# A change to a kernel

A Trainium2 kernel in raw Bass. Each change is traced through the code before it is run; then its result is given, and at the end why.

## The inputs

From the reference program:

~~~python
D_MODEL = 1024
BATCH = 1
SEQ = 512
DEPTH = 2
DA_HEADS = 4
DA_QK_DIM = 64
DA_V_DIM = 2 * DA_QK_DIM
DA_QK_WIDTH = DA_HEADS * 2 * DA_QK_DIM
DA_WIDTH = DA_HEADS * DA_V_DIM
ROPE_THETA = 500000.0
ROT_DIM = DA_QK_DIM // 4
Q_BLOCK = 128
HG_HEADS = 4
HG_K_DIM = 128
HG_V_DIM = 128
HG_K_WIDTH = HG_HEADS * HG_K_DIM
HG_V_WIDTH = HG_HEADS * HG_V_DIM
HG_CHUNK = 64
FFN_HIDDEN = -(-8 * D_MODEL // (3 * 256)) * 256
NORM_EPS = 1e-6
IN_SIZES = (DA_QK_WIDTH, DA_QK_WIDTH, DA_WIDTH,
            HG_K_WIDTH, HG_K_WIDTH, HG_K_WIDTH, HG_V_WIDTH, HG_V_WIDTH,
            D_MODEL, D_MODEL)
IN_WIDTH = sum(IN_SIZES)
DEPTH_2 = 1
N_Q_HEADS = 8
N_KV_HEADS = 2
HEAD_DIM = 64
Q_GROUP = N_Q_HEADS // N_KV_HEADS
ATTN_WIDTH = N_Q_HEADS * HEAD_DIM
KV_WIDTH = N_KV_HEADS * HEAD_DIM
WINDOW = 128
BLOCK = 128
N_BUCKETS = 32
MAX_DISTANCE = 128
NEG_INF = -1e30
SSM_WIDTH = D_MODEL // 2
SSM_GROUP = 16
SSM_GROUPS = SSM_WIDTH // SSM_GROUP
SSM_STATE = 64
DT_MIN = 1e-3
def setup_inputs(seed=0):
    out = dict(first_inputs(seed))
    for name, value in second_inputs(seed + 1).items():
        if name != "x":
            out[name + "_2"] = value
    return out
def setup_inputs(seed=0):
    import zlib
    import numpy as np
    out = dict(_drawn_inputs(seed))
    spreads = {}
    factors = {'da_norm': 3.727,
     'hg_norm': 6.02,
     'ffn_norm': 2.699,
     'sinks_2': 8.0,
     'lam_re_2': 64.0,
     'b_re_2': 3.062,
     'b_im_2': 3.071,
     'c_re_2': 3.086,
     'c_im_2': 3.091}
    for name, (base, spread) in spreads.items():
        noise = np.random.default_rng([zlib.crc32(name.encode()), seed]).standard_normal(out[name].shape)
        drawn = base * np.exp(spread * noise) if base else spread * noise
        out[name] = __import__('jax').numpy.asarray(drawn.astype(out[name].dtype))
    for name, factor in factors.items():
        out[name] = (out[name] * factor).astype(out[name].dtype)
    return out
~~~

## The kernel

This version passes the check below. Parts that the changes do not touch are left out, as marked.

~~~python
import math
from contextlib import ExitStack
import numpy as np
import concourse.bass as bass
from concourse import mybir
F32 = mybir.dt.float32
F32R = mybir.dt.float32r
I32 = mybir.dt.int32
U8 = mybir.dt.uint8
ALU = mybir.AluOpType
ACT = mybir.ActivationFunctionType
AX = mybir.AxisListType
ds = bass.ds
P = 128
D = 1024
S = 512
KD = D // P
TB = S // P
DEPTH = 2
HEADS = 4
BW = HEADS * P
FT = -(-8 * D // (3 * 256)) * 2
EPS = 1e-6
UC = 256
UNIT = KD * UC
C_AQ, C_AK, C_AV, C_BQ, C_BFF, C_BFB, C_BI, C_BG, C_GA, C_GB = (
    0, 512, 1024, 1536, 2048, 2560, 3072, 3584, 4096, 5120)
WIN_RUNS = [(C_BFF, 2), (C_BQ, 1), (C_BI, 1), (C_AQ, 3), (C_GA, 4), (C_BG, 1)]
U_BFF, U_BQ, U_BI, U_ATT, U_GATES, U_BG, U_WA, U_WB, U_WO, U_GU, U_DN, U_LAYER = (
    0, 2, 3, 4, 7, 11, 12, 13, 14, 16, 27, 33)
J_WA, J_WB, J_WO, J_GU, J_DN, J_LAYER = 12, 14, 16, 18, 29, 31
QH, KVH, HD = 8, 2, 64
D_FF = 4 * D
GROUPS, GC, NS = 32, 16, 64
PAIRS = GROUPS // 2
CT = 8
CH = S // CT
NEG = -1e30
U_SECOND = 27
C2_Q, C2_K, C2_V, C2_U, C2_GA, C2_GB = 0, 512, 640, 768, 1280, 2304
TWO_PI = 2 * math.pi
PI_HI = 6.28125
PI_MID = float(np.float32(np.floor((TWO_PI - PI_HI) * 2**21) / 2**21))
PI_LO = float(np.float32(TWO_PI - PI_HI - PI_MID))
GELU = 2 * math.sqrt(2 / math.pi)
ROUND = 1.5 * 2**23
PI_MAX = 3.1415925
R_ATTN, R_FFN, R_DA, R_HG, R_LB, R_FINAL, R_PRE2, R_POST2, R_MPRE2, R_ALL = (
    0, 16, 32, 40, 48, 64, 72, 80, 88, 96)
L_NEXT, L_FFN, L_DA, L_HG, L_LB, L_OMLB, L_NLAM, L_ALL = 0, 8, 16, 20, 24, 32, 40, 41
KB = 1024
class Signal:
    def __init__(self, sem, per_layer=0, credit=0):
        self.sem, self.per, self.credit = sem, per_layer, credit
    def at(self, layer, k):
        return layer * self.per + (k + self.credit)
def step(m, s, k):
    return m + (s + k) // 2, (s + k) % 2
def lam_init(layer):
    return 0.8 - 0.6 * math.exp(-0.3 * layer)
def t5_bucket(d, buckets=32, most=128):
    exact = buckets // 2
    if d < exact:
        return d
    f = np.float32(np.log(np.float32(d) / np.float32(exact))) / np.float32(math.log(most / exact))
    return min(exact + int(np.float32(f) * np.float32(buckets - exact)), buckets - 1)
def build_kernel(nc, io):
    with ExitStack() as ctx:
        build_in(nc, io, ctx)
def build_in(nc, io, ctx):
    def sb(name, shape, dt=F32):
        return ctx.enter_context(nc.sbuf_tensor(name, shape, dt))
    def sem(name, per_layer=0, credit=0):
        return Signal(ctx.enter_context(nc.semaphore(name)), per_layer, credit)
    xT = sb("xT", [P, KD, S])
    h_hi_at = nc.sbuf_base
    h_hi = sb("h_hi", [P, KD, S], F32R)
    h_lo_at = nc.sbuf_base
    h_lo = sb("h_lo", [P, KD, S], F32R)
    raw = sb("raw", [P, 2, UNIT])
    w_hi = sb("w_hi", [P, 2, UNIT], F32R)
    w_lo = sb("w_lo", [P, 2, UNIT], F32R)
    ARENA = 107 * KB
# ... lines 84 to 89 left out
    par = sb("par", [P, R_ALL])
# ... lines 91 to 106 left out
    st2 = sb("st2", [P, 6, 4])
    def at(name, kb, shape, dt=F32):
        n = 4 * int(np.prod(shape[1:])) if dt != U8 else int(np.prod(shape[1:]))
        assert kb * KB + n <= ARENA, name
        return nc.alloc_sbuf_tensor_at(name, shape, dt, offset=base + int(kb * KB))
    rms = at("rms", 104, [P, S])
    sq = at("sq", 88, [P, 6, S])
# ... lines 114 to 121 left out
    par_rows = at("par_rows", 16, [R_ALL, P])
# ... lines 123 to 128 left out
    QQ = at("QQ", 0, [P, 4, HEADS, S])
# ... lines 130 to 175 left out
    U = at("U", 60, [P, GROUPS, CH])
# ... lines 177 to 210 left out
    t5_dram = nc.dram_tensor("t5_dram", (QH, 3 * P), F32, kind="Internal").ap()
    psG = ctx.enter_context(nc.psum_tensor("psG", [P, 4, S], F32))
    psH = ctx.enter_context(nc.psum_tensor("psH", [P, 4, S], F32))
    DNORMS = 2
    NT = 2 * KD + HEADS
    raw_in = [sem("raw_in0"), sem("raw_in1")]
    hi_done = sem("hi_done")
    lo_done = sem("lo_done", credit=2)
# ... lines 219 to 221 left out
    ld_par, ld_misc = sem("ld_par"), sem("ld_misc")
    consts = sem("consts")
    setup = sem("setup")
    setup_pe = sem("setup_pe")
    setup_act = sem("setup_act")
    x_tr = sem("x_tr")
    x_cp = sem("x_cp")
# ... lines 229 to 238 left out
    n_hi = sem("n_hi", NT)
    n_lo = sem("n_lo", NT)
# ... lines 241 to 278 left out
    block = ctx.enter_context(nc.Block())
    def w_src(m, s, src, eng):
        eng.wait_ge(lo_done.sem, m * 2 + (s + 1))
        k, c = src.shape[1], src.shape[2]
        dst = raw[:, s, 0:k * c].rearrange("p (k c) -> p k c", k=k)
        for half in (slice(0, 64), slice(64, P)):
            eng.dma_start(dst[half], src[half]).then_inc(raw_in[s].sem, 16)
    def split_hi(act, m, s):
        act.wait_ge(raw_in[s].sem, m * 32 + 32)
        act.wait_ge(tick.sem, m * 4 + (2 * s + 2))
        act.copy(w_hi[:, s, :], raw[:, s, :]).then_inc(hi_done.sem, 1)
    def T(m, s, half):
        return m * 4 + (2 * s + 1 + half + tick.credit)
    def triple(pe, out, a_hi, a_lo, b_hi, b_lo, first, last):
        pe.matmul(out, a_hi, b_hi, start=first, stop=False)
        pe.matmul(out, a_hi, b_lo, start=False, stop=False)
        return pe.matmul(out, a_lo, b_hi, start=False, stop=last)
    def unit_ready(pe, m, s):
        pe.wait_ge(lo_done.sem, m * 2 + (s + 1 + lo_done.credit))
    def bank_ready(pe, jm, b):
        pe.wait_ge(psum_free[b].sem, jm + 1)
    def pe_feature(pe, m, s, jm, b, x_hi, x_lo, k_wait=None, tiles=(0, 1), by_tile=False):
        if 0 in tiles:
            unit_ready(pe, m, s)
            bank_ready(pe, jm, b)
        wh = w_hi[:, s, :].rearrange("p (k c) -> p k c", k=KD)
        wl = w_lo[:, s, :].rearrange("p (k c) -> p k c", k=KD)
        if by_tile:
            for k in range(KD):
                k_wait(k)
                for j in tiles:
                    c = slice(j * P, (j + 1) * P)
                    mm = triple(pe, psG[:, 2 * b + j, :], wh[:, k, c], wl[:, k, c], x_hi[:, k, :], x_lo[:, k, :],
                                k == 0, k == KD - 1)
                    if k == KD - 1:
                        mm.then_inc(tick.sem, 1)
            return
        for j in tiles:
            for k in range(KD):
                if k_wait is not None and j == 0:
                    k_wait(k)
                c = slice(j * P, (j + 1) * P)
                mm = triple(pe, psG[:, 2 * b + j, :], wh[:, k, c], wl[:, k, c], x_hi[:, k, :], x_lo[:, k, :],
                            k == 0, k == KD - 1)
            mm.then_inc(tick.sem, 1)
    def pe_token(pe, m, s, jm, halves=(0, 1)):
# ... lines 325 to 352 left out
    def slot(pair, buf):
        at_pair = 1 if pair == 3 and buf.shape[1] == 6 else pair
        return slice(2 * at_pair, 2 * at_pair + 2)
    def square_pair(act, layer, i, pair, src, buf):
        two = slice(2 * pair, 2 * pair + 2)
        if pair == 3 and buf.shape[1] == 6:
            act.wait_ge(d_early.sem, d_early.at(layer, i + 1))
        act.activation(buf[:, slot(pair, buf), :], src[:, two, :], ACT.Square).then_inc(d_sq.sem, 1)
    def fold(dve, layer, i, pair, buf):
        dve.wait_ge(d_sq.sem, d_sq.at(layer, 4 * i + pair + 1))
        mm = dve.tensor_tensor(buf[:, 0:2, :], buf[:, 0:2, :], buf[:, slot(pair, buf), :], ALU.add)
        if pair == 1:
            mm.then_inc(d_early.sem, 1)
        dve.drain()
        if pair == 3:
            dve.tensor_tensor(buf[:, 0, :], buf[:, 0, :], buf[:, 1, :], ALU.add).then_inc(d_fold.sem, 1)
    def weigh(dve, pair):
# ... lines 370 to 380 left out
        if pair == 3:
            mm.then_inc(d_fold.sem, 1)
    def sum_pe(pe, layer, i, buf, bank=0):
        pe.wait_ge(d_fold.sem, d_fold.at(layer, i + 1))
        pe.matmul(psH[:, bank, :], ones[:, 0:1].broadcast_to([P, P]), buf[:, 0, :], start=True, stop=True)\
          .then_inc(d_ss.sem, 1)
    def rms_act(act, layer, i):
        act.wait_ge(d_ss.sem, d_ss.at(layer, i + 1))
        act.activation(rms[:, :], psH[:, 0, :], ACT.Sqrt, scale=1.0 / D, bias=eps_ap).then_inc(d_sd.sem, 1)
    def inverse_rms(dve, layer, i):
        dve.wait_ge(d_sd.sem, d_sd.at(layer, i + 1))
        dve.reciprocal(rms[:, :], rms[:, :])
        dve.drain()
    def gained_hi(act, layer, t0, k, src, gain):
        act.activation(h_hi[:, k, :], src[:, k, :], ACT.Copy, scale=gain[:, k:k + 1]).then_inc(n_hi.sem, 1)
    def gained_lo(dve, layer, t0, k, src, gain):
        dve.wait_ge(n_hi.sem, n_hi.at(layer, t0 + k + 1))
        dve.scalar_tensor_tensor(out=h_lo[:, k, :], in0=src[:, k, :], scalar=gain[:, k:k + 1],
                                 in1=h_hi[:, k, :].bitcast(F32), op0=ALU.mult, op1=ALU.subtract)\
           .then_inc(n_lo.sem, 1)
    def columns_pe(pe, row, cut, at_col):
        for t in range(TB):
            mm = pe.matmul(psH[:, 1, at_col + 2 * t:at_col + 2 * t + 2], cut(row[0:1, :], t), ones[0:1, 0:2],
                           start=True, stop=True)
        return mm
    def in_order(row, t):
        return row[:, t * P:(t + 1) * P]
    def in_fours(row, t):
        return row.rearrange("p (m i) -> p i m", i=4)[:, t]
    def columns_copy(act, dst, at_col):
        return act.copy(dst[:, :], psH[:, 1, at_col:at_col + 2 * TB].rearrange("p (t two) -> p t two", two=2)[:, :, 0])
    def split_act(act, layer, tmp, hi, n):
        for k in range(n):
            act.wait_ge(n_tmp.sem, n_tmp.at(layer, k + 1))
            act.copy(hi(k), tmp[:, k, :]).then_inc(n_hi.sem, 1)
    def split_dve(dve, layer, t0, src, tmp, gain, scale, hi, lo, n):
        for k in range(n + 1):
            if k < n:
                dve.scalar_tensor_tensor(out=tmp[:, k, :], in0=src[:, k, :], scalar=gain[:, k:k + 1],
                                         in1=scale(k), op0=ALU.mult, op1=ALU.mult).then_inc(n_tmp.sem, 1)
            if k > 0:
                dve.wait_ge(n_hi.sem, n_hi.at(layer, t0 + k))
                dve.tensor_tensor(lo(k - 1), tmp[:, k - 1, :], hi(k - 1).bitcast(F32), ALU.subtract)\
                   .then_inc(n_lo.sem, 1)
    def heads_act(act, layer):
        act.activation(sq_a[:, :, :], oa[:, :, :], ACT.Square)
        act.activation(sq_b[:, :, :], ob[:, :, :], ACT.Square).then_inc(n_sq.sem, 1)
        act.wait_ge(n_ss.sem, n_ss.at(layer, 1))
        act.activation(hrm[0:2 * HEADS, :], psH[0:2 * HEADS, 0, :], ACT.Sqrt, scale=1.0 / P,
                       bias=eps_ap[0:2 * HEADS, :]).then_inc(n_sd.sem, 1)
    def heads_sum_pe(pe, layer):
        pe.wait_ge(n_sq.sem, n_sq.at(layer, 1))
        for n in range(2 * HEADS):
            mm = pe.matmul(psH[0:2 * HEADS, 0, :], one_hot[:, 2 * HEADS - n:4 * HEADS - n],
                           (sq_a, sq_b)[n // HEADS][:, n % HEADS, :], start=n == 0, stop=n == 2 * HEADS - 1)
        mm.then_inc(n_ss.sem, 1)
    def heads_inverse(dve, layer):
        dve.wait_ge(n_sd.sem, n_sd.at(layer, 1))
        dve.reciprocal(hrm[0:2 * HEADS, :], hrm[0:2 * HEADS, :])
        dve.drain()
        dve.tensor_copy(hr_parts[0:2 * HEADS, :], hrm[0:2 * HEADS, :])
        dve.drain()
        dve.tensor_tensor(hr_parts[32:32 + 2 * HEADS, :], hrm[0:2 * HEADS, :], hr_parts[0:2 * HEADS, :].bitcast(F32),
                          ALU.subtract).then_inc(n_rs.sem, 1)
    PARTS = 32 + 2 * HEADS
    def heads_spread_pe(pe, layer, b):
        if b == 0:
            pe.wait_ge(n_rs.sem, n_rs.at(layer, 1))
        else:
            pe.wait_ge(n_tmp.sem, n_tmp.at(layer, HEADS))
        for a in range(HEADS):
            n = b * HEADS + a
            mm = pe.matmul(psH[:, a, :], two_hot[0:PARTS, n:n + 1].broadcast_to([PARTS, P]), hr_parts[0:PARTS, :],
                           start=True, stop=True)
        mm.then_inc(n_rb.sem, 1)
    eps_ap = small[:, 48:49]
    T_ATTN, T_DA, T_FFN = 0, KD, KD + HEADS
    def halves(x, h):
        return x[:, :, :].rearrange("p a (n two i) -> p (a n) two i", two=2, i=h)
    def totals(level):
        n = HEADS * S >> level
        t = Tx if level % 2 == 0 else Ty
        return t[:, :, 0:n]
    ALL_PAIRS = DEPTH * U_LAYER + U_SECOND
# ... lines 465 to 488 left out
    def level_mix(act, layer, lv):
        if lv == 1:
            act.wait_ge(lev_mm.sem, lev_mm.at(layer, 1))
        else:
            act.wait_ge(lev_k.sem, lev_k.at(layer, lv - 1))
            act.wait_ge(lev_mm.sem, lev_mm.at(layer, lv))
        i = 1 << (lv - 1)
        act.copy(halves(k_mix, i)[:, :, 0, :], halves(Kf, i)[:, :, 0, :])
        act.copy(halves(k_mix, i)[:, :, 1, :], halves(Kb, i)[:, :, 1, :]).then_inc(mix_cp.sem, 1)
    def mixed_q(a, blk, i):
        both = QQ[:, 0, a, blk * P:(blk + 1) * P]
        return bass.AP(both.tensor, both.offset,
                       [[both.ap[0][0], P], [2 * i, P // (2 * i)], [2 * HEADS * S + i, 2], [1, i]])
# ... lines 502 to 515 left out
    def level_copy(dve, layer, lv):
        if lv:
            dve.memset(small[:, 63:64], 0.0)
        for a in range(HEADS):
            if lv == 0:
                mm = dve.tensor_copy(s_diag[:, a, :], psH[:, a, :])
            else:
                m = masks[:, lv - 1:lv, :].broadcast_to([P, TB, P])
                mm = dve.copy_predicated(s_diag[:, a, :].rearrange("p (b t) -> p b t", b=TB), m,
                                         psH[:, a, :].rearrange("p (b t) -> p b t", b=TB))
        mm.then_inc(lev_cp.sem, 1)
        dve.wait_ge(lev_cp.sem, lev_cp.at(layer, lv + 1))
    def blk(x, a, j):
        return x[:, a, j * P:(j + 1) * P]
    def mate_pe(pe, layer):
        pe.wait_ge(lev_up.sem, lev_up.at(layer, 9))
        pe.wait_ge(lev_cp.sem, lev_cp.at(layer, 8))
        for a in range(HEADS):
            for s in range(TB):
                k, q = (Kf, Qf) if s % 2 == 0 else (Kb, Qb)
                mm = pe.matmul(psH[:, a, s * P:(s + 1) * P], blk(k, a, s), blk(q, a, s ^ 1), start=True, stop=True)
        mm.then_inc(lev_mm.sem, 1)
# ... lines 538 to 583 left out
    def qk_pe(pe, layer):
        for n, x in enumerate((a_q, a_k)):
            pe.wait_ge(rope_d.sem, rope_d.at(layer, n + 1))
            for a in range(HEADS):
                i = n * HEADS + a
                if not n and a >= 2:
                    pe.wait_ge(av_cp.sem, av_cp.at(layer, a + 1))
                if n:
                    pe.wait_ge(qk_cp.sem, qk_cp.at(layer, i - 3))
                for t in range(TB):
                    mm = pe.transpose(psH[:, a, t * P:(t + 1) * P], x[:, t, a * P:(a + 1) * P], ident[:, :])
                mm.then_inc(qk_tr.sem, 1)
    def qk_act(act, layer):
        for i in range(2 * HEADS):
            act.wait_ge(qk_tr.sem, qk_tr.at(layer, i + 1))
            if i < HEADS:
                act.activation(qT[:, i, :], psH[:, i, :], ACT.Copy, scale=64 ** -0.5).then_inc(qk_cp.sem, 1)
            else:
                act.copy(kT[:, i - HEADS, :], psH[:, i - HEADS, :]).then_inc(qk_cp.sem, 1)
    STEPS = HEADS * TB
    def attention_pe(pe, layer):
        um, jm = layer * U_LAYER, layer * J_LAYER
# ... lines 606 to 695 left out
    def reduce_angle(dve, out, ang, k, cosine):
# ... lines 697 to 707 left out
            dve.tensor_scalar(out, out, math.pi / 2, None, ALU.add)
            dve.drain()
        return dve.tensor_scalar(out, out, PI_MAX, -PI_MAX, ALU.min, ALU.max)
    def setup_pool(pool):
        pool.sem_inc(lo_done.sem, lo_done.credit)
        pool.memset(ident[:, :], 0.0).then_inc(consts.sem, 1)
        pool.memset(ones[:, :], 1.0).then_inc(consts.sem, 1)
        pool.memset(small[:, 48:49], EPS).then_inc(consts.sem, 1)
        pool.iota(iota_s[:, :], [[0, P]], base=0, channel_multiplier=1).then_inc(consts.sem, 1)
        pool.iota(iota_t[:, :], [[1, P]], base=0, channel_multiplier=0).then_inc(consts.sem, 1)
        pool.wait_ge(consts.sem, 5)
        pool.affine_select(out=ident[:, :], in_=ident[:, :], compare_op=ALU.not_equal, fill=1.0, base=0,
                           pattern=[[-1, P]], channel_multiplier=1).then_inc(consts.sem, 1)
    def first_weights(s):
        return io["w_in"][0, :, C_BFF + UC * s:C_BFF + UC * (s + 1)].rearrange("(k p) c -> p k c", p=P)
    def setup_sync(sp):
        rows = [(R_ATTN, io["attn_norm"].rearrange("l (k p) -> (l k) p", p=P)),
                (R_FFN, io["ffn_norm"].rearrange("l (k p) -> (l k) p", p=P)),
                (R_DA, io["da_norm"].rearrange("l (k p) -> (l k) p", p=P)),
                (R_HG, io["hg_norm"].rearrange("l (k p) -> (l k) p", p=P)),
                (R_LB, io["hg_lb_logits"].rearrange("d l (k p) -> (d l k) p", p=P)),
                (R_FINAL, io["final_norm"].rearrange("(k p) -> k p", p=P)),
                (R_PRE2, io["norm_mix_pre_2"].rearrange("l (k p) -> (l k) p", p=P)),
                (R_POST2, io["norm_mix_post_2"].rearrange("l (k p) -> (l k) p", p=P)),
                (R_MPRE2, io["norm_mlp_pre_2"].rearrange("l (k p) -> (l k) p", p=P))]
        for r, src in rows:
            sp.dma_start(par_rows[r:r + src.shape[0], :], src).then_inc(ld_par.sem, 16)
        w_src(0, 0, first_weights(0), sp)
        for a in range(TB):
            sp.dma_start(x_tok[:, a, :], io["x"].rearrange("a (t p) d -> p (a t) d", p=P)[:, a, :])\
              .then_inc(ld_x[a].sem, 16)
        w_src(0, 1, first_weights(1), sp)
        sp.dma_start(lam_rows[:, :, :].rearrange("p a d -> p (a d)"),
                     io["da_lambda"].rearrange("l a d -> (l a d)").partition_broadcast(P))\
          .then_inc(ld_misc.sem, 16)
        with nc.allow_non_contiguous_dma(reason="512 positions, one word each"):
            sp.dma_start(pos_i[:, :], io["positions"].rearrange("a (t p) -> p (a t)", p=P)).then_inc(ld_misc.sem, 16)
    def x_bank(k):
        return (psG, psH)[k // TB][:, k % TB, :]
    def setup_pe_part(pe):
        pe.sem_inc(tick.sem, tick.credit)
        pe.wait_ge(consts.sem, 6)
        pe.wait_ge(ld_par.sem, 144)
        pe.transpose(psH[:, 3, 0:R_ALL], par_rows[:, :], ident[0:R_ALL, 0:R_ALL]).then_inc(setup_pe.sem, 1)
        for t in range(TB):
            pe.wait_ge(ld_x[t].sem, 16)
            for k in range(KD):
                if t == 0 and k == KD - 1:
                    pe.wait_ge(setup.sem, 1)
                mm = pe.transpose(x_bank(k)[:, t * P:(t + 1) * P], x_tok[:, t, k * P:(k + 1) * P], ident[:, :])
                if t == TB - 1:
                    mm.then_inc(x_tr.sem, 1)
    def setup_dve(dve):
        dve.sem_inc(psum_free[0].sem, 1)
        dve.sem_inc(f2_q.sem, f2_q.credit)
        dve.sem_inc(psum_free[1].sem, 1)
        dve.wait_ge(setup_pe.sem, 1)
        dve.tensor_copy(par[:, :], psH[:, 3, 0:R_ALL])
        dve.drain().then_inc(setup.sem, 1)
        dve.tensor_tensor(small[:, 0:KD], par[:, R_FINAL:R_FINAL + KD], par[:, R_FINAL:R_FINAL + KD], ALU.mult)
        for k in range(KD):
            dve.wait_ge(x_tr.sem, k + 1)
            dve.tensor_copy(xT[:, k, :], x_bank(k)).then_inc(x_cp.sem, 1)
            if k:
                gained_lo(dve, 0, T_ATTN, k - 1, xT, par[:, R_ATTN:R_ATTN + KD])
        gained_lo(dve, 0, T_ATTN, KD - 1, xT, par[:, R_ATTN:R_ATTN + KD])
        for p in range(1, 4):
            fold(dve, 0, 0, p, sq)
    def setup_scalars(dve):
        lg = par[:, R_LB:R_LB + 16].rearrange("p (d l a) -> p d l a", d=2, l=DEPTH)
        dve.tensor_tensor(lbw[:, 0], lg[:, :, 0, :], lg[:, :, 1, :], ALU.max)
        dve.drain()
        for l in range(DEPTH):
            mm = dve.tensor_tensor(lbw[:, 1 + l], lg[:, :, l, :], lbw[:, 0], ALU.subtract)
        mm.then_inc(setup.sem, 1)
        dve.wait_ge(ld_misc.sem, 32)
        lam = lam_rows[:, :, :].rearrange("p (a b) d -> p a b d", b=2)
        dve.tensor_tensor(lam[:, :, 0, :], lam[:, :, 0, :], lam[:, :, 1, :], ALU.mult)
        dve.tensor_copy(pos_f[:, :], pos_i[:, :])
        dve.drain()
        dve.tensor_reduce(small[:, 50:54], lam[:, :, 0, :], AX.X, ALU.add)
        for f in range(8):
            dve.tensor_scalar(ropew[:, 0, :, f], pos_f[:, :], inv_freq[f], None, ALU.mult)
        dve.drain()
        reduce_angle(dve, ropew[:, 1], ropew[:, 0], ropec[:, :, :], True)
        reduce_angle(dve, ropew[:, 2], ropew[:, 0], ropes[:, :, :], False)
        dve.drain().then_inc(setup.sem, 1)
        dve.wait_ge(setup_act.sem, 1)
        dve.tensor_tensor(lbw[:, 3], lbw[:, 1], lbw[:, 2], ALU.add)
        dve.drain()
        dve.reciprocal(lbw[:, 0], lbw[:, 3])
        dve.drain()
        for l in range(DEPTH):
            dve.tensor_tensor(lbw[:, 1 + l], lbw[:, 1 + l], lbw[:, 0], ALU.mult)
        dve.drain()
        dve.tensor_tensor(lbw[:, 3], lbw[:, 1], lbw[:, 2], ALU.add)
        dve.tensor_copy(lbw[:, 4], lbw[:, 1])
        dve.drain()
        for l in range(DEPTH):
            p0 = lay[:, l, :]
            dve.tensor_tensor(p0[:, L_LB:L_LB + 8].rearrange("p (d a) -> p d a", d=2), lbw[:, 4 - l], lbw[:, 1],
                              ALU.subtract)
            if l < DEPTH - 1:
                dve.tensor_copy(p0[:, L_NEXT:L_NEXT + 8], par[:, R_ATTN + 8 * l + 8:R_ATTN + 8 * l + 16])
            else:
                dve.tensor_tensor(p0[:, L_NEXT:L_NEXT + 8], par[:, R_FINAL:R_FINAL + 8], par[:, R_PRE2:R_PRE2 + 8],
                                  ALU.mult)
            dve.tensor_copy(p0[:, L_FFN:L_FFN + 8], par[:, R_FFN + 8 * l:R_FFN + 8 * l + 8])
            dve.tensor_scalar(p0[:, L_DA:L_DA + 4], par[:, R_DA + 4 * l:R_DA + 4 * l + 4], 1.0 - lam_init(l), None,
                              ALU.mult)
            dve.tensor_copy(p0[:, L_HG:L_HG + 4], par[:, R_HG + 4 * l:R_HG + 4 * l + 4])
            dve.scalar_tensor_tensor(out=p0[:, L_NLAM:L_NLAM + 1], in0=small[:, 55 + 2 * l:56 + 2 * l],
                                     scalar=-lam_init(l), in1=small[:, 54 + 2 * l:55 + 2 * l], op0=ALU.add,
                                     op1=ALU.subtract)
        dve.drain()
        for l in range(DEPTH):
            dve.tensor_scalar(lay[:, l, L_OMLB:L_OMLB + 8], lay[:, l, L_LB:L_LB + 8], -1.0, 1.0, ALU.mult, ALU.add)
    def setup_masks(dve):
        dve.wait_ge(consts.sem, 5)
        dve.tensor_tensor(xor[:, :], iota_s[:, :], iota_t[:, :], ALU.bitwise_xor)
        dve.drain()
        for j in range(7):
            dve.tensor_scalar(masks[:, j, :], xor[:, :], float(1 << j), None, ALU.is_ge)
        dve.wait_ge(consts.sem, 6)
        dve.tensor_tensor(two_hot[:, :], ident[:, 0:2 * HEADS], ident[:, 32:32 + 2 * HEADS], ALU.add)
        dve.memset(one_hot[:, :], 0.0)
        dve.drain()
        dve.memset(one_hot[:, 2 * HEADS:2 * HEADS + 1], 1.0)
    def setup_act_part(act):
        act.wait_ge(setup.sem, 2)
        act.activation(lbw[:, 1:3], lbw[:, 1:3], ACT.Exp)
        act.wait_ge(setup.sem, 3)
        act.activation(small[:, 54:58], small[:, 50:54], ACT.Exp)
        act.activation(ropec[:, :, :], ropew[:, 1], ACT.Sin)
        act.activation(ropes[:, :, :], ropew[:, 2], ACT.Sin)
        act.drain().then_inc(setup_act.sem, 1)
    def layer_sync(sp, l):
        def w(name, rows, cols):
            return io[name][ds(l, 1), rows, cols].rearrange("a (k p) c -> p (a k) c", p=P)
# ... lines 847 to 862 left out
            for s in range(2):
                w_src(m + i + U_WO, s, w("w_o", slice(0, D), ds(i * 512 + 256 * s, UC)), sp)
        with sp.Fori(0, FT // 2) as i:
            for s, name in enumerate(("w_gate", "w_up")):
                w_src(m + i + U_GU, s, w(name, slice(0, D), ds(i * UC, UC)), sp)
        for u in range(12):
            k0 = KD * (u % 3)
            rows = slice(k0 * P, min(k0 + KD, FT) * P)
            w_src(m + U_DN + u // 2, u % 2, w("w_down", rows, slice(UC * (u // 3), UC * (u // 3) + UC)), sp)
            tables_sync(sp, l, u)
    def layer_pe(pe, l):
        um, jm = l * U_LAYER, l * J_LAYER
        def first_tile(k):
            pe.wait_ge(n_lo.sem, n_lo.at(l, T_ATTN + k + 1))
        for u in range(6):
            if l == 0 and u < 2:
                pe.wait_ge(x_cp.sem, 2 * u + 2)
            pe_feature(pe, um + u // 2, u % 2, jm + u // 2, u % 2, h_hi, h_lo, first_tile if u == 0 else None,
                       by_tile=u == 0)
            if u == 0:
                sum_pe(pe, l, 0, sq)
            if u == 3:
                pe.wait_ge(r_ok.sem, r_ok.at(l, 1))
                columns_pe(pe, rms, in_order, 0).then_inc(r_mm.sem, 1)
        for lv in range(8):
            level_pe(pe, l, lv)
            u = 6 + lv
            pe_token(pe, um + u // 2, u % 2, jm + u // 2, (0, 1) if lv < 7 else (0,))
        mate_pe(pe, l)
        pe_token(pe, um + u // 2, u % 2, jm + u // 2, (1,))
        for a in range(HEADS + 1):
            if a < HEADS:
                far_pe(pe, l, a)
            if a:
                hgrn_out_pe(pe, l, a - 1)
# ... lines 898 to 904 left out
        heads_spread_pe(pe, l, 1)
        pe.wait_ge(n_lo.sem, n_lo.at(l, T_DA + HEADS))
        pe_branch(pe, um + U_WA, 0, jm + J_WA, o_hi, o_lo, 0)
        pe_branch(pe, um + U_WA, 1, jm + (J_WA + 1), o_hi, o_lo, 0)
# ... lines 909 to 912 left out
        def merged_tile(k):
            pe.wait_ge(m_lod.sem, m_lod.at(l, k + 1))
# ... lines 915 to 917 left out
        def ffn_tile(k):
            pe.wait_ge(n_lo.sem, n_lo.at(l, T_FFN + k + 1))
        pe_feature(pe, um + U_GU, 0, jm + J_GU, 0, h_hi, h_lo, ffn_tile)
        sum_pe(pe, l, 1, sq)
# ... lines 922 to 925 left out
        for p in range(4):
            bank_ready(pe, jm + (J_DN + p // 2), p % 2)
            for v in range(3):
                u = 3 * p + v
                def hidden_tile(k, v=v):
                    pe.wait_ge(f_lod.sem, f_lod.at(l, KD * v + k + 1))
                pe_part(pe, um + (U_DN + u // 2), u % 2, p % 2, hid_hi, hid_lo, KD * v,
                        min(KD, FT - KD * v), v == 0, v == 2, hidden_tile if p == 0 else None)
                tables_pe(pe, l, u)
    def pe_part(pe, m, s, b, x_hi, x_lo, k0, nk, first, last, k_wait=None):
        unit_ready(pe, m, s)
        wh = w_hi[:, s, 0:nk * UC].rearrange("p (k c) -> p k c", k=nk)
        wl = w_lo[:, s, 0:nk * UC].rearrange("p (k c) -> p k c", k=nk)
        for j in range(2):
            for k in range(nk):
                if k_wait is not None and j == 0:
                    k_wait(k)
                c = slice(j * P, (j + 1) * P)
                mm = triple(pe, psG[:, 2 * b + j, :], wh[:, k, c], wl[:, k, c], x_hi[:, k0 + k, :],
                            x_lo[:, k0 + k, :], first and k == 0, last and k == nk - 1)
            mm.then_inc(tick.sem, 1)
    def layer_act(act, l):
        um = l * U_LAYER
# ... lines 949 to 1001 left out
        def output_gate(u):
            m, s = um + U_BG, u
            split_hi(act, m + 1, s)
            act.wait_ge(bg_z.sem, bg_z.at(l, 2 * u + 2))
            act.activation(sg[:, 2 * u:2 * u + 2, :], sg[:, 2 * u:2 * u + 2, :], ACT.Sigmoid).then_inc(g_sig.sem, 1)
# ... lines 1007 to 1010 left out
        for a in range(HEADS):
            act.wait_ge(g_mul.sem, g_mul.at(l, a + 1))
            act.copy(o_hi[:, HEADS + a, :], ob[:, a, :]).then_inc(g_hi.sem, 1)
        for u in range(4):
            if u < 2:
                split_hi(act, um + (U_WA + 1 + u // 2), u % 2)
                continue
            for k in range(4 * (u - 2), 4 * (u - 2) + 4):
                act.wait_ge(m_sum.sem, m_sum.at(l, k + 1))
                act.copy(m_hi[:, k, :], ga[:, k, :]).then_inc(m_hid.sem, 1)
            split_hi(act, um + (U_WA + 1 + u // 2), u % 2)
        for p in range(4):
# ... lines 1023 to 1056 left out
    def layer_dve(dve, l):
        um = l * U_LAYER
# ... lines 1059 to 1113 left out
        def output_gate(a):
            m, s, j = um + U_BG, a // 2, a % 2
            dve.wait_ge(tick.sem, T(m, s, j))
            mm = dve.tensor_tensor(sg[:, a, :], psG[:, a, :], rms[:, :], ALU.mult).then_inc(bg_z.sem, 1)
            if j:
                dve.drain().then_inc(psum_free[s].sem, 1)
# ... lines 1120 to 1137 left out
        for a in range(HEADS):
            dve.wait_ge(g_hi.sem, g_hi.at(l, a + 1))
            dve.tensor_tensor(o_lo[:, HEADS + a, :], ob[:, a, :], o_hi[:, HEADS + a, :].bitcast(F32),
                              ALU.subtract).then_inc(g_lo.sem, 1)
        dve.wait_ge(g_sig.sem, g_sig.at(l, 4))
        for u in range(2):
# ... lines 1144 to 1163 left out
        for p in range(4):
# ... lines 1165 to 1167 left out
            for j in range(2):
                k = 2 * p + j
                dve.wait_ge(tick.sem, T(um + (U_WO + p // 2), s, j))
                dve.tensor_tensor(xT[:, k, :], xT[:, k, :], psG[:, 2 * s + j, :], ALU.add).then_inc(x_done.sem, 1)
                if j:
                    dve.drain().then_inc(psum_free[s].sem, 1)
# ... lines 1174 to 1176 left out
        with dve.Fori(0, FT // 2) as i:
# ... lines 1178 to 1191 left out
            for j in range(2):
                dve.wait_ge(f_hid.sem, f_hid.at(l, 0) + i * 2 + (j + 1))
                dve.tensor_tensor(hid_lo[:, ds(i * 2 + j, 1), :].rearrange("p a t -> p (a t)"), ht[:, j, :],
                                  hid_hi[:, ds(i * 2 + j, 1), :].bitcast(F32).rearrange("p a t -> p (a t)"),
                                  ALU.subtract).then_inc(f_lod.sem, 1)
        dve.drain()
        dve.tensor_tensor(rms[:, :], rms[:, :], rms[:, :], ALU.mult)
        dve.drain()
        for p in range(4):
# ... lines 1201 to 1207 left out
            for j in range(2):
# ... lines 1209 to 1213 left out
                dve.drain()
                dve.tensor_tensor(xT[:, k, :], xT[:, k, :], xtmp[:, 0, :], ALU.add).then_inc(x_done.sem, 1)
                dve.drain()
                if p == 3:
# ... lines 1218 to 1224 left out
    TW = 2 * PAIRS * (CT + 1 + CT + 2 * GC)
    bias_d = nc.dram_tensor("bias_d", (P, QH * 2 * P), F32, kind="Internal").ap()
    tab_d = nc.dram_tensor("tab_d", (P, TW), F32, kind="Internal").ap()
    win_d = nc.dram_tensor("win_d", (P, 2, PAIRS, P), F32, kind="Internal").ap()
    wt_d = nc.dram_tensor("wt_d", (P, 2, PAIRS, CT * GC), F32, kind="Internal").ap()
    kern_d = nc.dram_tensor("kern_d", (GC, GROUPS, 2 * P), F32, kind="Internal").ap()
    rot_d = nc.dram_tensor("rot_d", (P, 2 * PAIRS * CH), F32, kind="Internal").ap()
    def hat(name, kb, shape, dt=F32):
        assert kb * KB + 4 * int(np.prod(shape[1:])) <= 32 * KB, name
        return nc.alloc_sbuf_tensor_at(name, shape, dt, offset=h_hi_at + int(kb * KB))
# ... lines 1235 to 1251 left out
    HP = PAIRS // 2
# ... lines 1253 to 1268 left out
    ROW_TR, FLIP_MM, C_TR, WIN_TR, K_MM = 1, 2, 3, 4, 6
    DT_OK, MAG_OK, BIAS_OK, WIN_OK = 1, 2, 3, 4
# ... lines 1271 to 1333 left out
    def tables_stored(act, l):
        if l == 0:
            act.wait_ge(st_bias.sem, 16)
            act.wait_ge(st_tab.sem, 16)
            act.wait_ge(st_win.sem, 32)
        else:
            act.wait_ge(st_wt.sem, 64)
            act.wait_ge(st_kern.sem, 80)
            act.wait_ge(st_rot.sem, 16)
# ... lines 1343 to 1404 left out
    def tables_dve(dve, l, p):
        if l == 0 and p == 0:
            small_tables(dve)
        if l == 0 and p == 1:
            input_tables(dve)
        if l == 1 and p == 0:
            output_tables(dve)
        if l == 1 and p == 1:
            kernel_tables(dve)
            rotations(dve)
    def small_tables(d):
        a = s5
        DT, LR, LI, MAG, CO, SI, AR, AI, FR, FI, A, B, C = range(13)
        def tt(o, x, y, op):
            return d.tensor_tensor(o, x, y, op)
# ... lines 1420 to 1568 left out
    def rotations(dve):
        tt, a = dve.tensor_tensor, s5
        CO, SI = 4, 5
# ... lines 1572 to 1594 left out
    UB, JB = DEPTH * U_LAYER, DEPTH * J_LAYER
    V_U, V_Q, V_KV, V_GLU, V_WS, V_WA, V_WO, V_FA, V_DA, V_FB, V_DB = 0, 2, 4, 9, 14, 16, 18, 22, 30, 38, 46
    V_G = (5, 6, 7, 8, 10, 11, 12, 13)
    K_U, K_Q, K_KV, K_GLU, K_WS, K_WA, K_WO, K_FA, K_DA, K_FB, K_DB = 0, 2, 4, 9, 15, 19, 23, 27, 35, 39, 47
    K_G = (5, 6, 7, 8, 11, 12, 13, 14)
    STEPS2 = (("gate", 3), ("glu", 0), ("gate", 4), ("gate", 5), ("gate", 6), ("gate", 7), ("ssm", 0), ("ssm", 1))
    def un(k):
        return step(UB, 0, k)
    def jn(k):
        return step(JB, 0, k)
    def Tn(k, half):
        return T(*un(k), half)
    def split_next(act, k):
        if k + 2 < 2 * U_SECOND:
            split_hi(act, *un(k + 2))
# ... lines 1610 to 1626 left out
    Y_SS, Y_SP = 1, 2
    Y_SD, Y_DG = 1, 2
# ... lines 1629 to 1636 left out
        def w_gate(g):
            w_src(*un(V_G[g]), w2[:, :, C2_GA + UC * g:C2_GA + UC * (g + 1)], sp)
# ... lines 1639 to 1698 left out
    def second_pool(pool):
        pool.memset(exch[:, :], 0.0).then_inc(consts.sem, 1)
        pool.wait_ge(consts.sem, 7)
        pool.affine_select(out=exch[:, :], in_=exch[:, :], compare_op=ALU.not_equal, fill=1.0, base=-(P - 1),
                           pattern=[[1, P]], channel_multiplier=1).then_inc(consts.sem, 1)
    r_h2 = rms
    def scales_dve(dve):
        dve.wait_ge(d_sd.sem, d_sd.at(DEPTH, 1))
        dve.reciprocal(r_x1[:, :], rms[:, :])
        dve.wait_ge(d_ss.sem, d_ss.at(DEPTH, 2))
        dve.drain()
        dve.tensor_tensor(rms[:, :], r_x1[:, :], psH[:, 1, :], ALU.mult)
        dve.drain()
        dve.tensor_tensor(rms[:, :], rms[:, :], r_x1[:, :], ALU.mult)
        dve.drain().then_inc(r2_sq.sem, 1)
        inverse_rms(dve, DEPTH, 1)
        dve.tensor_tensor(r_h2[:, :], r_x1[:, :], rms[:, :], ALU.mult)
        dve.drain().then_inc(r2_ok.sem, 1)
    def half_pe(pe, kind, n, tiles):
        if kind == "gate":
            pe_feature(pe, *un(V_G[n]), *jn(K_G[n]), h_hi, h_lo, tiles=tiles)
        elif kind == "glu":
            pe_branch2(pe, V_GLU, K_GLU, z_hi, z_lo, lambda k: pe.wait_ge(z_lod.sem, k + 1),
                       tuple(2 * h + j for h in tiles for j in range(2)))
        else:
            pe_branch2(pe, V_WS + n, K_WS + 2 * n, zz_hi, zz_lo, lambda k: pe.wait_ge(zz_lod.sem, k + 1),
                       tuple(2 * h + j for h in tiles for j in range(2)))
# ... lines 1726 to 1769 left out
        jm, b = jn(K_KV)
# ... lines 1771 to 1785 left out
        def y_bank(n, i):
            return psH[CH * n:CH * n + CH, 2 * (i % 2) + i // 8, i // 2 % 4 * P:(i // 2 % 4 + 1) * P]
# ... lines 1788 to 1857 left out
        def merged_tile(k):
            pe.wait_ge(m2_lod.sem, k + 1)
        for k in range(4):
            pe_feature(pe, *un(V_WO + k), *jn(K_WO + k), m2_hi, m2_lo, merged_tile if k == 0 else None)
        def column_sums(tile, first, last):
            for c in range(TB):
                mm = pe.matmul(psH[:, c, 0:2], sq_y2[:, tile, c * P:(c + 1) * P], ones[:, 0:2],
                               start=first, stop=last)
            return mm
# ... lines 1867 to 1875 left out
        def mlp_tile(k):
            pe.wait_ge(n_lo.sem, n_lo.at(DEPTH, KD + k + 1))
# ... lines 1878 to 1961 left out
    def bank2(j, t):
        return 2 * jn(j + t // 2)[1] + t % 2
    def gate_tile(t):
        return (g2a, g2b)[t // KD][:, t % KD, :]
    def gate_sigmoid(act, t):
        act.wait_ge(g2_z.sem, t + 1)
        act.activation(gate_tile(t), gate_tile(t), ACT.Sigmoid).then_inc(g2_sig.sem, 1)
    def gate_scaled(dve, t):
        n, j = t // 2, t % 2
        b = jn(K_G[n])[1]
        dve.wait_ge(tick.sem, Tn(V_G[n], j))
        dve.tensor_tensor(gate_tile(t), psG[:, 2 * b + j, :], r_h2[:, :], ALU.mult).then_inc(g2_z.sem, 1)
        if j:
            dve.drain().then_inc(psum_free[b].sem, 1)
    def attention_out(act, n):
        act.wait_ge(l_av.sem, n + 1)
        rows = slice(HD * (n % 2), HD * (n % 2) + HD)
        act.copy(q2[rows, :, (n // 2) * P:(n // 2 + 1) * P],
                 psH[rows, 2, :].rearrange("p (j q) -> p j q", j=4)).then_inc(l_ov.sem, 1)
    def glu_sigmoid(act, h):
        act.wait_ge(tick.sem, Tn(V_GLU, h))
        for t in (2 * h, 2 * h + 1):
            mm = act.activation(z_w[:, 0, t, :], psG[:, bank2(K_GLU, t), :], ACT.Sigmoid)
        mm.then_inc(psum_free[jn(K_GLU + h)[1]].sem, 1)
        act.drain().then_inc(glu_sg.sem, 1)
    def second_act(act):
# ... lines 1988 to 2042 left out
        for n in range(8):
# ... lines 2044 to 2054 left out
            if n == 3:
                for f in range(4):
                    act.wait_ge(zz_ok.sem, f + 1)
                    act.copy(zz_hi[:, f, :], z2[:, f, :]).then_inc(zz_hid.sem, 1)
            if kind == "gate":
                gate_sigmoid(act, 2 * i_unit)
# ... lines 2061 to 2065 left out
            w = 2 if n // 2 else 1
            act.copy(pT[:, 0:w, :], psH[:, 2:2 + w, :]).then_inc(l_pt.sem, 1)
        attention_out(act, 7)
        act.drain()
        for f in range(4):
            act.copy(o2_hi[:, f, :], q2[:, f, :]).then_inc(o2_hid.sem, 1)
        split_next(act, V_WS + 1)
        for k in range(2):
            for t in range(4 * k, 4 * k + 4):
                act.wait_ge(m2_sum.sem, t + 1)
                act.copy(m2_hi[:, t, :], g2a[:, t, :]).then_inc(m2_hid.sem, 1)
            split_next(act, V_WA + k)
        for k in range(4):
# ... lines 2079 to 2091 left out
        act.activation(y_col[:, 0, :], psH[:, :, 0], ACT.Sqrt,
                       scale=1.0 / D, bias=eps_ap).then_inc(y_act.sem, 1)
        act.wait_ge(y_dve.sem, Y_RS)
        for c in range(TB):
# ... lines 2096 to 2102 left out
        for half, vf, kf in ((0, V_FA, K_FA), (1, V_FB, K_FB)):
            with act.Fori(0, 4) as i:
                for s in range(2):
# ... lines 2106 to 2108 left out
                    for j in range(2):
                        t = 2 * s + j
                        act.wait_ge(f2_q.sem, i * 4 + (16 * half + t - 1 + f2_q.credit))
                        act.wait_ge(tick.sem, T(m, s, j))
                        mm = act.activation(r2[:, j, :], psG[:, 2 * b + j, :], ACT.Relu).then_inc(f2_r.sem, 1)
                    act.drain().then_inc(psum_free[b].sem, 1)
                    for j in range(2):
                        t = 2 * s + j
                        act.wait_ge(f2_q.sem, i * 4 + (16 * half + t + 1 + f2_q.credit))
                        act.copy(hid2_hi[:, ds(i * 4 + t, 1), :].rearrange("p a t -> p (a t)"), hq2[:, j, :])\
                           .then_inc(f2_hid.sem, 1)
# ... lines 2120 to 2142 left out
    def down_first(act, c):
        act.wait_ge(y_dve.sem, Y_R3)
        for t in range(TB):
            b = jn(K_DA + 2 * c + t // 2)[1]
            act.wait_ge(tick.sem, Tn(V_DA + 4 * c + 3, t // 2))
            mm = act.activation(y2t[:, t, S * c:S * c + S], psG[:, 2 * b + t % 2, :], ACT.Copy, scale=r3c[:, t:t + 1])
            if t % 2:
                mm.then_inc(psum_free[b].sem, 1)
        act.drain().then_inc(y_x2.sem, 1)
    def lg_w(n):
        return lg[:, :, 0:(2 * P if n // 2 else P)]
# ... lines 2154 to 2184 left out
    def second_dve(dve):
# ... lines 2186 to 2232 left out
        def gated(gate, u, k, v, pairs=(0, 1)):
            for j in range(2 * pairs[0], 2 * pairs[-1] + 2):
                t = 4 * u + j
                dve.wait_ge(tick.sem, Tn(v, j // 2))
                mm = tt(gate[:, t, :], gate[:, t, :], psG[:, bank2(k, j), :], ALU.mult)
                if j % 2:
                    mm.then_inc(psum_free[jn(k + j // 2)[1]].sem, 1)
        def gated_ssm(u, h):
            dve.wait_ge(g2_sig.sem, KD + 4 * u + 2 * h + 2)
            gated(g2b, u, K_WS + 2 * u, V_WS + u, (h,))
        for n in range(8):
# ... lines 2244 to 2284 left out
            if n == 3:
                for f in range(4):
                    dve.wait_ge(zz_hid.sem, f + 1)
                    tt(zz_lo[:, f, :], z2[:, f, :], zz_hi[:, f, :].bitcast(F32), ALU.subtract).then_inc(zz_lod.sem, 1)
        for f in range(4):
            dve.wait_ge(o2_hid.sem, f + 1)
            tt(o2_lo[:, f, :], q2[:, f, :], o2_hi[:, f, :].bitcast(F32), ALU.subtract).then_inc(o2_lod.sem, 1)
        gated_ssm(1, 1)
        for u in range(2):
# ... lines 2294 to 2308 left out
        m, s = un(V_FA)
        dve.wait_ge(lo_done.sem, m * 2 + (s + 1 + lo_done.credit))
        m, s = un(V_FA + 1)
        dve.wait_ge(raw_in[s].sem, m * 32 + 32)
        dve.wait_ge(tick.sem, Tn(V_WO + 3, 1))
        dve.tensor_copy(w_hi[:, s, :], raw[:, s, :]).then_inc(hi_done.sem, 1)
        dve.wait_ge(y_act.sem, Y_SD)
        dve.reciprocal(y_col[:, 1, :], y_col[:, 0, :]).then_inc(y_dve.sem, 1)
        dve.wait_ge(y_ok.sem, 4)
        dve.wait_ge(y_pe.sem, Y_SP)
        for k in range(KD + 1):
            if k < KD:
                tt(psH[:, 1 + k % 2, :], y2[:, k, :], psH[:, 0, :], ALU.mult)
                dve.drain()
                tt(xT[:, k, :], xT[:, k, :], psH[:, 1 + k % 2, :], ALU.add).then_inc(x2_ok.sem, 1)
            if k:
                gained_lo(dve, DEPTH, KD, k - 1, xT, par[:, R_MPRE2:R_MPRE2 + KD])
        for p in range(1, 4):
            fold(dve, DEPTH, 1, p, sq_x2)
        for half, vf, kf, vd, kd in ((0, V_FA, K_FA, V_DA, K_DA), (1, V_FB, K_FB, V_DB, K_DB)):
            with dve.Fori(0, 4) as i:
                for s in range(2):
# ... lines 2331 to 2335 left out
                    for j in range(2):
                        t = 2 * s + j
                        dve.wait_ge(f2_hid.sem, i * 4 + (16 * half + t + 1))
                        tt(hid2_lo[:, ds(i * 4 + t, 1), :].rearrange("p a t -> p (a t)"), hq2[:, j, :],
                           hid2_hi[:, ds(i * 4 + t, 1), :].bitcast(F32).rearrange("p a t -> p (a t)"),
                           ALU.subtract).then_inc(f2_lod.sem, 1)
            if half == 0:
                dve.wait_ge(d_ss.sem, d_ss.at(DEPTH, 3))
# ... lines 2344 to 2368 left out
    def down_second(dve, c, t):
        b = jn(K_DB + 2 * c + t // 2)[1]
        if c and t % 2 == 0:
            dve.wait_ge(x2_tr.sem, TB + t // 2 + 1)
        else:
            dve.wait_ge(tick.sem, Tn(V_DB + 4 * c + 3, t // 2))
        dve.scalar_tensor_tensor(out=y2t[:, t, S * c:S * c + S], in0=psG[:, 2 * b + t % 2, :], scalar=r3c[:, t:t + 1],
                                 in1=y2t[:, t, S * c:S * c + S], op0=ALU.mult, op1=ALU.add).then_inc(y_ok.sem, 1)
        if t % 2:
            dve.drain().then_inc(psum_free[b].sem, 1)
    @block.sync
    def _(sp):
        setup_sync(sp)
        for l in range(DEPTH):
            layer_sync(sp, l)
        second_sync(sp)
    @block.gpsimd
    def _(pool):
        setup_pool(pool)
        second_pool(pool)
        with pool.Fori(0, ALL_PAIRS) as m:
            for s in range(2):
                pool.wait_ge(hi_done.sem, m * 2 + (s + 1))
                pool.tensor_tensor(w_lo[:, s, :], raw[:, s, :], w_hi[:, s, :].bitcast(F32), ALU.subtract)\
                    .then_inc(lo_done.sem, 1)
        pool.wait_ge(ld_gain.sem, 16)
        for t in range(TB):
            pool.wait_ge(y_ok.sem, 8 + t + 1)
            pool.tensor_tensor(yg[:, t, S:D], y2t[:, t, S:D], gain_row[:, S:D], ALU.mult).then_inc(yg_ok.sem, 1)
    @block.scalar
    def _(act):
        split_hi(act, 0, 0)
        for p in range(4):
            for k in (2 * p, 2 * p + 1):
                act.wait_ge(x_cp.sem, k + 1)
                gained_hi(act, 0, T_ATTN, k, xT, par[:, R_ATTN:R_ATTN + KD])
            if p == 1:
                split_hi(act, 0, 1)
        for p in range(4):
            square_pair(act, 0, 0, p, xT, sq)
        for l in range(DEPTH):
            layer_act(act, l)
        second_act(act)
    @block.vector
    def _(dve):
        setup_dve(dve)
        for l in range(DEPTH):
            layer_dve(dve, l)
        second_dve(dve)
    @block.tensor
    def _(pe):
        setup_pe_part(pe)
        for l in range(DEPTH):
            layer_pe(pe, l)
        second_pe(pe)
_INS = ["x", "positions", "w_in", "da_lambda", "da_norm", "hg_lb_logits", "hg_norm", "w_a", "w_b", "w_o", "attn_norm",
# ... lines 2425 to 2428 left out
def kernel(**inputs):
# ... lines 2430 to 2435 left out
    for name in _INS:
        a = _np.ascontiguousarray(inputs[name])
        arrays[f"in_{name}_dram"] = a
        io[name] = nc.dram_tensor(f"in_{name}_dram", a.shape, _mybir.dt.from_np(a.dtype), kind="ExternalInput").ap()
    io["out"] = nc.dram_tensor("out_0_dram", (1, S, D), F32, kind="ExternalOutput").ap()
# ... lines 2441 to 2444 left out
~~~

## The check

Each version is built for the chip and then run in the instruction-level simulator with its race detector on. The run must end, and the outputs must be finite and agree with the reference within bounds. A version can fail by a data race, a semaphore race, a deadlock, NaN or inf, wrong values, a read of memory that it has not written, or a refusal by the build. The simulator fills memory that was never written with NaN and refuses most reads of bytes that still belong to an earlier tile.

## Change 1, to the kernel above

~~~diff
--- before.py
+++ after.py
@@ -394,8 +394,10 @@
     def gained_hi(act, layer, t0, k, src, gain):
         act.activation(h_hi[:, k, :], src[:, k, :], ACT.Copy, scale=gain[:, k:k + 1]).then_inc(n_hi.sem, 1)
     def gained_lo(dve, layer, t0, k, src, gain):
+        gained_lo_of(dve, layer, t0, k, src[:, k, :], gain)
+    def gained_lo_of(dve, layer, t0, k, tile, gain):
         dve.wait_ge(n_hi.sem, n_hi.at(layer, t0 + k + 1))
-        dve.scalar_tensor_tensor(out=h_lo[:, k, :], in0=src[:, k, :], scalar=gain[:, k:k + 1],
+        dve.scalar_tensor_tensor(out=h_lo[:, k, :], in0=tile, scalar=gain[:, k:k + 1],
                                  in1=h_hi[:, k, :].bitcast(F32), op0=ALU.mult, op1=ALU.subtract)\
            .then_inc(n_lo.sem, 1)
     def columns_pe(pe, row, cut, at_col):
@@ -720,7 +722,8 @@
                            pattern=[[-1, P]], channel_multiplier=1).then_inc(consts.sem, 1)
     def first_weights(s):
         return io["w_in"][0, :, C_BFF + UC * s:C_BFF + UC * (s + 1)].rearrange("(k p) c -> p k c", p=P)
-    def setup_sync(sp):
+    def setup_loads_act(act):
+        w_src(0, 0, first_weights(0), act)
         rows = [(R_ATTN, io["attn_norm"].rearrange("l (k p) -> (l k) p", p=P)),
                 (R_FFN, io["ffn_norm"].rearrange("l (k p) -> (l k) p", p=P)),
                 (R_DA, io["da_norm"].rearrange("l (k p) -> (l k) p", p=P)),
@@ -731,8 +734,8 @@
                 (R_POST2, io["norm_mix_post_2"].rearrange("l (k p) -> (l k) p", p=P)),
                 (R_MPRE2, io["norm_mlp_pre_2"].rearrange("l (k p) -> (l k) p", p=P))]
         for r, src in rows:
-            sp.dma_start(par_rows[r:r + src.shape[0], :], src).then_inc(ld_par.sem, 16)
-        w_src(0, 0, first_weights(0), sp)
+            act.dma_start(par_rows[r:r + src.shape[0], :], src).then_inc(ld_par.sem, 16)
+    def setup_sync(sp):
         for a in range(TB):
             sp.dma_start(x_tok[:, a, :], io["x"].rearrange("a (t p) d -> p (a t) d", p=P)[:, a, :])\
               .then_inc(ld_x[a].sem, 16)
@@ -765,12 +768,16 @@
         dve.tensor_copy(par[:, :], psH[:, 3, 0:R_ALL])
         dve.drain().then_inc(setup.sem, 1)
         dve.tensor_tensor(small[:, 0:KD], par[:, R_FINAL:R_FINAL + KD], par[:, R_FINAL:R_FINAL + KD], ALU.mult)
+        dve.wait_ge(hi_done.sem, 1)
+        dve.tensor_tensor(w_lo[:, 0, :], raw[:, 0, :], w_hi[:, 0, :].bitcast(F32), ALU.subtract).then_inc(lo_done.sem, 1)
+        dve.wait_ge(x_tr.sem, 1)
+        dve.tensor_copy(xT[:, 0, :], x_bank(0)).then_inc(x_cp.sem, 1)
         for k in range(KD):
-            dve.wait_ge(x_tr.sem, k + 1)
+            gained_lo_of(dve, 0, T_ATTN, k, xT[:, k, :] if k < 2 else x_bank(k), par[:, R_ATTN:R_ATTN + KD])
+        dve.wait_ge(hi_done.sem, 2)
+        dve.tensor_tensor(w_lo[:, 1, :], raw[:, 1, :], w_hi[:, 1, :].bitcast(F32), ALU.subtract).then_inc(lo_done.sem, 1)
+        for k in range(2, KD - 3):
             dve.tensor_copy(xT[:, k, :], x_bank(k)).then_inc(x_cp.sem, 1)
-            if k:
-                gained_lo(dve, 0, T_ATTN, k - 1, xT, par[:, R_ATTN:R_ATTN + KD])
-        gained_lo(dve, 0, T_ATTN, KD - 1, xT, par[:, R_ATTN:R_ATTN + KD])
         for p in range(1, 4):
             fold(dve, 0, 0, p, sq)
     def setup_scalars(dve):
@@ -875,11 +882,15 @@
         def first_tile(k):
             pe.wait_ge(n_lo.sem, n_lo.at(l, T_ATTN + k + 1))
         for u in range(6):
-            if l == 0 and u < 2:
-                pe.wait_ge(x_cp.sem, 2 * u + 2)
-            pe_feature(pe, um + u // 2, u % 2, jm + u // 2, u % 2, h_hi, h_lo, first_tile if u == 0 else None,
-                       by_tile=u == 0)
-            if u == 0:
+            if l == 0 and u == 1:
+                pe.wait_ge(x_cp.sem, KD - 4)
+                pe_feature(pe, um, 1, jm, 1, h_hi, h_lo, tiles=(0,))
+                sum_pe(pe, l, 0, sq)
+                pe_feature(pe, um, 1, jm, 1, h_hi, h_lo, tiles=(1,))
+            else:
+                pe_feature(pe, um + u // 2, u % 2, jm + u // 2, u % 2, h_hi, h_lo, first_tile if u == 0 else None,
+                           by_tile=u == 0)
+            if l > 0 and u == 0:
                 sum_pe(pe, l, 0, sq)
             if u == 3:
                 pe.wait_ge(r_ok.sem, r_ok.at(l, 1))
@@ -2386,7 +2397,8 @@
     def _(pool):
         setup_pool(pool)
         second_pool(pool)
-        with pool.Fori(0, ALL_PAIRS) as m:
+        pool.wait_ge(lo_done.sem, 2 + lo_done.credit)
+        with pool.Fori(1, ALL_PAIRS) as m:
             for s in range(2):
                 pool.wait_ge(hi_done.sem, m * 2 + (s + 1))
                 pool.tensor_tensor(w_lo[:, s, :], raw[:, s, :], w_hi[:, s, :].bitcast(F32), ALU.subtract)\
@@ -2397,13 +2409,23 @@
             pool.tensor_tensor(yg[:, t, S:D], y2t[:, t, S:D], gain_row[:, S:D], ALU.mult).then_inc(yg_ok.sem, 1)
     @block.scalar
     def _(act):
+        setup_loads_act(act)
         split_hi(act, 0, 0)
-        for p in range(4):
-            for k in (2 * p, 2 * p + 1):
-                act.wait_ge(x_cp.sem, k + 1)
-                gained_hi(act, 0, T_ATTN, k, xT, par[:, R_ATTN:R_ATTN + KD])
-            if p == 1:
+        act.wait_ge(setup.sem, 1)
+        act.wait_ge(x_tr.sem, 2)
+        act.copy(xT[:, 1, :], x_bank(1))
+        act.wait_ge(x_cp.sem, 1)
+        for k in range(KD):
+            act.wait_ge(x_tr.sem, k + 1)
+            act.activation(h_hi[:, k, :], x_bank(k) if k else xT[:, 0, :], ACT.Copy,
+                           scale=par[:, R_ATTN + k:R_ATTN + k + 1]).then_inc(n_hi.sem, 1)
+            if k == 4:
                 split_hi(act, 0, 1)
+        for k in range(KD - 3, KD):
+            act.wait_ge(n_lo.sem, n_lo.at(0, T_ATTN + k + 1))
+            act.copy(xT[:, k, :], x_bank(k))
+        act.wait_ge(x_cp.sem, KD - 4)
+        act.drain()
         for p in range(4):
             square_pair(act, 0, 0, p, xT, sq)
         for l in range(DEPTH):
~~~

### Trace

1. Hunks in order.
- `gained_lo` becomes a wrapper of `gained_lo_of`, whose `in0=tile` may be SBUF or PSUM.
- `setup_loads_act` takes `w_src(0, 0, ...)` and the nine `par_rows` loads from the SP queue to ACT's. Touches raw[:, 0], raw_in[0], ld_par.
- `setup_dve`: DVE now makes w_lo for both slots of pair 0 (lo_done). It copies xT tile 0, runs all eight `gained_lo_of`, then copies tiles 2 to 4 (x_cp).
- `layer_pe`: the waits `x_cp >= 2*u + 2` go. Unit 1 waits `x_cp >= KD - 4` and is cut around `sum_pe`.
- Pool: waits for lo_done, then its loop starts at 1.
- ACT block: tiles 1 and 5 to 7 of xT are copied by ACT; h_hi is made from `x_bank(k)`, except tile 0.

2. Banks first. `x_bank(k)` is `(psG, psH)[k // TB][:, k % TB, :]`. Tiles 0 to 3 sit in psG banks 0 to 3, tiles 4 to 7 in psH banks 0 to 3. Unit 0 on PE writes `psG[:, 2 * b + j, :]` with b = 0, so psG banks 0 and 1. Unit 1 has b = 1, so banks 2 and 3. Each tile of 512 fp32 is one 2 KiB bank.

3. lo_done. Pool adds the credit, 2. ACT's `w_src(0, 0)` waits for 1 and SP's `w_src(0, 1)` for 2. Can DVE's increment meet either early? It needs hi_done 1, which needs raw_in[0] at 32, which needs the ACT wait for 1, which needs the credit of 2 added at once. So both waits are met by the credit. DVE takes the count to 3 and then 4; Pool waits for 4 before its trip m = 1, where hi_done must be 3. The later `w_src` of pair 1 waits for 3 and 4. Same totals as before, and one incrementer at a time.

4. Does the start deadlock? ACT issues its DMAs, splits unit 0 (raw_in[0] 32, tick from `pe.sem_inc`), then waits setup 1. DVE gets there after setup_pe 1, which needs ld_par 144 = 9 * 16. DVE's wait for hi_done 1 is served before ACT's setup wait. ACT then waits x_tr 2, x_cp 1; DVE gives x_cp 1 after x_tr 1. ACT's n_hi trips need only x_tr. At k = 4 ACT calls `split_hi(act, 0, 1)`, whose hi_done 2 DVE needs only after its own eight low parts. No cycle.

5. x_cp. DVE gives 1 for tile 0 and `range(2, 5)` gives 3, total 4 = KD - 4. ACT waits for 4 before the squares, and PE waits for 4 before unit 1. Tiles 1, 5, 6 and 7 are ACT's own writes, followed by `act.drain()`. The squares have every tile.

6. PE's unit 1 writes psG banks 2 and 3. Who reads them? ACT for h_hi 2 and 3, DVE for low parts and copies of tiles 2 and 3. DVE's copies follow `n_hi >= 8` on its queue, and x_cp 4 comes after the last one. Every reader is finished before that write.

7. `sum_pe` writes psH bank 0, which held tile 4. It waits d_fold, after the folds, after the squares, after all the copies. ACT's late copies of tiles 5 to 7 read psH banks 1, 2 and 3 while DVE copies tiles 2 to 4 from other banks; each waits `n_lo >= k + 1`, so DVE is done with that bank. These are fenced by counts.

8. Unit 0, where the wait `x_cp >= 2` went. PE's waits now are `unit_ready` (lo_done 3), `bank_ready` (psum_free[0] at 1, given at DVE's start) and, by tile, `first_tile(k)`: n_lo at k + 1. With `by_tile`, the trip k = 0 does both j: `for j in tiles:` calls `triple(pe, psG[:, 2 * b + j, :], ...)`, so after n_lo 1 alone PE writes bank 0 and then bank 1.

Bank 0: DVE copied it into xT[:, 0] before its first low part, and ACT's h_hi 0 reads xT. Low part 0 reads xT. Nothing reads bank 0 after n_lo 1.

Bank 1: ACT's `act.copy(xT[:, 1, :], x_bank(1))` is issued before h_hi 0; ACT is strict FIFO, so it precedes n_hi 1. DVE's low part 1 reads xT[:, 1]. And h_hi 1?

9. ACT's trip k = 1 has operand `x_bank(k) if k else xT[:, 0, :]`. The test is on k, so k = 1 takes `x_bank(1)`, which is psG bank 1. This read is issued after h_hi 0, whose n_hi 1 is the only ACT event that n_lo 1 stands for. DVE's low part 0 waits `n_hi >= 1`, not 2. So PE's k = 0, j = 1 matmul with `start=True` into bank 1 and ACT's read of bank 1 for h_hi 1 are both released by the same chain, with nothing between them.

Could something else order them? lo_done 3 comes before x_cp 1, so before h_hi 0. psum_free[0] comes at the start. x_tr is PE's own increment. n_hi 2 reaches PE only through n_lo 2, in trip k = 1, after all six matmuls of k = 0. No.

10. Does time hide it? ACT can start trip 1 at once, while DVE works on low part 0 and PE runs three matmuls into bank 0 first. The read may often finish in time, but that is no order. The Trainium skill's PSUM page says that two engines on the same bank and quadrant at once collide, and that PSUM must be guarded by bank with semaphores. If the matmul lands first, h_hi 1 holds partial products.

11. The rest, briefly. `gained_lo_of` has one PSUM input (tile) and SBUF h_hi and gain, legal for DVE. ACT reading fp32 PSUM is legal. The second `pe_feature` call with tiles (1,) skips its waits, which the first call made. No new buffers. Lines left out of `layer_act`, `layer_dve` and `layer_sync` are not needed here.

12. Ranking: counts, slots and the start-up all close. The unordered pair in step 9 exists on every schedule and comes very early, before any later effect on values. The forecast is a data race on psG bank 1 between ACT's h_hi 1 read and PE's first unit-0 matmul into that bank.

Verdict before the run: it fails with a data race (chance of passing: 5 in 100).

### Result

The version failed with a data race.

~~~text
PsumBankConflict: PSUM bank conflict (core 0): PE WRITE(psG) and the earlier Activation READ(psG) both use PSUM bank 1, partitions 0-31, and nothing orders them: the earlier instruction is Activation instruction #15 and engine PE is only synchronized with Activation instructions through #14.
Prior Instruction I-1041 : ACT Activation wait:S[x_tr]>=2 out=[dt.float32r@h_hi_set+512:[[4096, 128], [1, 512]]] in=[dt.float32@psG_set+512:[[2048, 128], [1, 512]], 0, dt.float32@par_set+1:[[96, 128], [1, 1]], 0] func=ActivationFunctionType.Copy  update:S[n_hi]++1
Current Instruction I-5389 :  PE Matmult out=[dt.float32@psG_set+512:[[2048, 128], [1, 512]]] in=[dt.float32r@h_hi_set:[[4096, 128], [1, 512]], dt.float32r@w_hi_set+128:[[4096, 128], [1, 128]]] start_tensor_calc=True stop_tensor_calc=False tile_size=(128, 128) tile_position=(0, 0) 
~~~

## Trying a fix

Step 9 found it. The message's PE write to psG bank 1 is unit 0's first matmul with j = 1; Activation #15 is h_hi 1, and #14 is h_hi 0. A repair can take that read off the bank, and xT[:, 1, :] already holds the tile.

~~~diff
--- before.py
+++ after.py
@@ -2415,8 +2415,9 @@
         act.wait_ge(x_tr.sem, 2)
         act.copy(xT[:, 1, :], x_bank(1))
+        act.drain()
         act.wait_ge(x_cp.sem, 1)
         for k in range(KD):
             act.wait_ge(x_tr.sem, k + 1)
-            act.activation(h_hi[:, k, :], x_bank(k) if k else xT[:, 0, :], ACT.Copy,
+            act.activation(h_hi[:, k, :], xT[:, k, :] if k < 2 else x_bank(k), ACT.Copy,
                            scale=par[:, R_ATTN + k:R_ATTN + k + 1]).then_inc(n_hi.sem, 1)
             if k == 4:
~~~

ACT's last read of psG bank 1 becomes its copy into xT[:, 1, :], issued before n_hi 1, which n_lo 1 carries to PE. The new read of xT[:, 1, :] follows ACT's own write, so a drain stands between them. No count or space changes, and banks 2 and 3 are released by x_cp 4. The remaining risk is a later fault that this early stop hid, such as a left-out wait on x_cp, whose total is now 4. Chance of passing: 86 in 100.

The patched version passed the check.

The run confirms that moving h_hi 1 off the bank removes the conflict and that no later fault stops the check; it was in the simulator, not on a chip. The patch cures the fault. It gives up the direct PSUM read for tile 1, and its drain also holds h_hi 0 behind the copy. Since h_hi 1 is the first to read that copy, and DVE's low part 1 waits for n_hi 2, the drain could stand after trip 0; that form was not run. Neither of the patch's two edits was run alone.

## Why change 1 failed

The rule is the message's and the PSUM page's: two engines may not use one bank and quadrant unless a semaphore orders them. Before the change ACT built h_hi from xT, and the dropped wait for x_cp 2 told PE that DVE had copied both banks. A run on the chip could go wrong too: colliding accesses are not arbitrated, raise an error and mostly give wrong read data. Whether the two would overlap in time was not run.

The trace in hindsight. Step 9 decided it: it read the operand's conditional and followed n_lo 1 back to n_hi 1 alone. Recounted, these numbers hold: lo_done 3 for unit 0, x_cp 1 + 3 = 4, six matmuls in trip k = 0.

Step 4 takes the tick wait as met by `pe.sem_inc`, though the credit's declaration is left out; the patched version's pass settles that wait in the simulator. It likewise settles, in the simulator, the doubts closed in steps 3 to 7. The trace named no second fault, and the run showed none.

To carry over. When a change moves an engine's operand from an SBUF copy to the PSUM bank itself and drops a wait on that copy, list the bank's readers anew and check that each one's completion reaches the next writer of that bank, including banks that a by-tile loop opens in its first trip.
